# A change to a kernel

A Trainium2 kernel in raw Bass. Each change is traced through the code before it is run; then its result is given, and at the end why.

## The inputs

From the reference program:

~~~python
D_MODEL = 1024
BATCH = 1
SEQ = 256
DEPTH = 2
CHUNK = 64
HEAD_DIM = 64
ATTN_WIDTH = D_MODEL // 2
RWKV_WIDTH = D_MODEL - ATTN_WIDTH
N_Q_HEADS = ATTN_WIDTH // HEAD_DIM
N_KV_HEADS = 2
GQA_GROUP = N_Q_HEADS // N_KV_HEADS
KV_WIDTH = N_KV_HEADS * HEAD_DIM
WINDOW = 128
WINDOW_CHUNKS = WINDOW // CHUNK
N_RWKV_HEADS = RWKV_WIDTH // HEAD_DIM
DECAY_LORA = max(32, int(round(1.8 * D_MODEL ** 0.5 / 32)) * 32)
AAA_LORA = max(32, int(round(1.8 * D_MODEL ** 0.5 / 32)) * 32)
GATE_LORA = max(32, int(round(0.6 * D_MODEL ** 0.8 / 32)) * 32)
RWKV_LNX_EPS = 64e-5
PEER_HEADS = 8
PEER_TOPK = 16
N_SUBKEYS = 128
N_EXPERTS = N_SUBKEYS * N_SUBKEYS
PEER_HALF = 128
PEER_TOKEN_BLOCK = 128
PLE_DIM = 256
NORM_EPS = 1e-6
NEG_INF = -1e30
OFF_Q = 0
OFF_K = OFF_Q + ATTN_WIDTH
OFF_V = OFF_K + KV_WIDTH
OFF_RWKV = OFF_V + KV_WIDTH
RWKV_IN = 3 * RWKV_WIDTH + DECAY_LORA + AAA_LORA + GATE_LORA
IN_WIDTH = OFF_RWKV + RWKV_IN
kernel_name = "hybrid_swa_rwkv7_peer_block"
~~~

The reference program's inputs, by name, type and shape:

~~~text
x: float32 [1, 256, 1024]
p: float32 [2, 1, 256, 256]
norm_mix: float32 [2, 1024]
w_in: float32 [2, 1024, 2592]
b_in: float32 [2, 2592]
attn_sinks: float32 [2, 8]
attn_out_norm: float32 [2, 512]
rwkv_mu: float32 [2, 1824]
rwkv_w0: float32 [2, 512]
rwkv_w_up: float32 [2, 64, 512]
rwkv_a0: float32 [2, 512]
rwkv_a_up: float32 [2, 64, 512]
rwkv_g_up: float32 [2, 160, 512]
rwkv_k_k: float32 [2, 512]
rwkv_k_a: float32 [2, 512]
rwkv_r_k: float32 [2, 8, 64]
rwkv_lnx_w: float32 [2, 512]
rwkv_lnx_b: float32 [2, 512]
w_out: float32 [2, 1024, 1024]
norm_ffn: float32 [2, 1024]
peer_wq: float32 [2, 1024, 2048]
peer_keys: float32 [2, 2, 128, 128]
peer_u: float32 [2, 16384, 1024]
peer_v: float32 [2, 16384, 1024]
norm_ple: float32 [2, 1024]
ple_proj: float32 [2, 256, 1024]
ple_gate: float32 [2, 1024, 1024]
norm_final: float32 [1024]
~~~

## The kernel

This version passes the check below. Parts that the changes do not touch are left out, as marked.

~~~python
from contextlib import ExitStack
import numpy as np
import concourse.bass as bass
from concourse import mybir
F32 = mybir.dt.float32
F32R = mybir.dt.float32r
U32 = mybir.dt.uint32
ALU = mybir.AluOpType
ACT = mybir.ActivationFunctionType
AX = mybir.AxisListType
P = 128
DEPTH, SEQ, D = 2, 256, 1024
TB = SEQ // P
KT = D // P
CHUNK, HD, NH, NKV = 64, 64, 8, 2
NCHUNK = SEQ // CHUNK
EPS, LNX_EPS = 1e-6, 64e-5
EXP_MINUS_HALF = float(np.exp(-0.5))
SLOPES = [float(2.0 ** (-8.0 * (h + 1) / NH)) for h in range(NH)]
RW_TILES, IN_TILES = 15, 21
T_LORA, T_GATE, T_Q, T_K, T_V = 12, 13, 15, 19, 20
PH, TOPK, NSUB = 8, 16, 128
HC = 2 * PH
SLOTS = PH * TOPK
NQ = 4
QT = NSUB // NQ
HELD = 2 * QT
GROUP = 8
NGROUPS = SEQ // GROUP
A_FIRST, A_SECOND, A_TOP = 24, 40, 48
RING, SLABW = 4, 2048
S_IN, S_LORA, S_OUT, S_WQ, S_PEER, S_GATE, S_PLE, S_ALL = 0, 11, 12, 16, 24, 152, 156, 160
S_UV, S_VV = S_PEER + HELD // 2, S_PEER + HELD // 2 + HELD
U_ALL, V_ALL, U_PRE, V_PRE = 156, 155, 23, 22
C_GMIX, C_GFFN, C_GPLE, C_BIN, C_MU = 0, 8, 16, 24, 45
C_W0, C_A0, C_KK, C_KA, C_RK, C_LNW, C_LNB, C_AN, C_SINK, C_KEYS = 60, 64, 68, 72, 76, 80, 84, 88, 92, 100
NVEC = C_KEYS + 2 * NSUB
K_ID, K_ONES, K_PMASK, K_LMASK, K_RESET, K_DIST0, K_DIST1, K_IOTA, K_IOTA16 = 0, 128, 256, 512, 1280, 1536, 1664, 1920, 2048
NCONST = 2064
LEVELS = 6
def fills(layer, n):
    per_layer = S_ALL // RING - (1 if n % RING else 0)
    return layer * per_layer + n // RING + 1
class Tile:
    def __init__(self, layer, slab, part, count):
        self.layer, self.slab, self.part, self.count = layer, slab, part, count
def projection_tile(layer, stage, k):
    slab, u, v = {"in": (S_IN, 0, 0), "out": (S_OUT, 11, 10), "wq": (S_WQ, 15, 14), "ple": (S_GATE, U_PRE + NSUB, V_PRE + NSUB)}[stage]
    return Tile(layer, slab + k // 2, k % 2, layer * (V_ALL if k % 2 else U_ALL) + (v if k % 2 else u) + k // 2)
def hybrid_encoder(nc, x, w_slabs, peer_slabs, vecs, consts, p_t, g_final, out):
    with ExitStack() as ctx:
        def sem(name):
            return ctx.enter_context(nc.semaphore(name))
        first = (nc.sbuf_base + 31) // 32 * 8
        def place(name, at, shape, dt=F32):
            return nc.alloc_sbuf_tensor_at(name, [P] + shape, dt, offset=4 * (first + at))
        xres = place("xres", 0, [TB, D])
        hTh = place("hTh", 2048, [KT, SEQ], F32R)
        hTl = place("hTl", 4096, [KT, SEQ], F32R)
        ring = place("ring", 6144, [RING, SLABW])
        cst = place("cst", 14336, [NCONST])
        vec = place("vec", 16400, [DEPTH, NVEC])
# ... lines 63 to 65 left out
        M = 19424
        UH = place("UH", M, [2, D], F32R)
        UL = place("UL", M + 2048, [2, D], F32R)
        VH = place("VH", M + 4096, [2, D], F32R)
        VL = place("VL", M + 6144, [2, D], F32R)
        R = M + 8192
# ... lines 72 to 91 left out
        X = place("X", M + 4096, [TB * NH, P])
        XT = place("XT", M + 6144, [TB * NH, P])
        PX = place("PX", M + 8192, [TB * NH, P])
# ... lines 95 to 115 left out
        ST = place("ST", R + 20480, [2, 4, P])
# ... lines 117 to 120 left out
        GA = place("GA", R, [HELD, SEQ])
        WH = place("WH", R + 16384, [2, SEQ], F32R)
        WL = place("WL", R + 16896, [2, SEQ], F32R)
# ... lines 124 to 141 left out
        PS = ctx.enter_context(nc.psum_tensor("PS", [P, 8, 512], F32))
# ... lines 143 to 155 left out
        part_hi, part_lo, part_used = ((sem("u" + n), sem("v" + n)) for n in ("_hi", "_lo", "_used"))
# ... lines 157 to 177 left out
        hot2_made, hots_made, spread_ps, gated = (sem(n) for n in ("hot2_made", "hots_made", "spread_ps", "gated"))
        ga_ready, w_hi, w_lo, peer_ps = (sem(n) for n in ("ga_ready", "w_hi", "w_lo", "peer_ps"))
        sgm_ready, ple_sum = (sem(n) for n in ("sgm_ready", "ple_sum"))
        out_ready, out_done = sem("out_ready"), sem("out_done")
        dve_step, act_step, pool_step = sem("dve_step"), sem("act_step"), sem("pool_step")
        block = ctx.enter_context(nc.Block())
        def raw(slab, part):
            return ring[:, slab % RING, part * D:(part + 1) * D]
        high, low = (UH, VH), (UL, VL)
        u0 = [U_ALL * L + U_PRE for L in range(DEPTH)]
        v0 = [V_ALL * L + V_PRE for L in range(DEPTH)]
        @block.sync
        def _(sp):
            sp.dma_start(xres[:], x).then_inc(in_x, 16)
            sp.dma_start(cst[:], consts).then_inc(in_c, 16)
            sp.dma_start(vec[:], vecs).then_inc(in_v, 16)
            def load(layer, n, src):
                sp.dma_start(ring[:, n % RING, :], src).then_inc(filled[n % RING], 16)
            def wait_split(part, count):
                sp.wait_ge(part_lo[part], count)
            def wait_free(L, n):
                before, Lb = (n - RING, L) if n >= RING else (S_GATE + n if n else S_PLE, L - 1)
                if Lb < 0:
                    return
                if before == S_LORA:
                    sp.wait_ge(lora_ps, 3 * (Lb + 1))
                elif before == S_LORA - 1:
                    wait_split(0, projection_tile(Lb, "in", IN_TILES - 1).count + 1)
                elif before < S_PEER:
                    stage, k = ("in", before) if before < S_LORA else ("out", before - S_OUT) if before < S_WQ else ("wq", before - S_WQ)
                    wait_split(1, projection_tile(Lb, stage, 2 * k + 1).count + 1)
                elif before >= S_GATE:
                    wait_split(1, projection_tile(Lb, "ple", 2 * (before - S_GATE) + 1).count + 1)
                else:
                    wait_split(1, v0[L] + NSUB - 2 * (S_GATE - 1 - before))
            for L in range(DEPTH):
                for n in range(S_PEER + RING):
                    wait_free(L, n)
                    load(L, n, w_slabs[L, n] if n < S_PEER else peer_slabs[L, n - S_PEER])
                    if L == 0 and n == RING - 1:
                        sp.dma_start(praw[:], p_t).then_inc(in_p, 16)
                with sp.Fori(0, (S_UV - S_PEER) // RING) as i:
                    for j in range(RING):
                        wait_split(0, u0[L] + 2 * (RING * i + j) + 2)
                        load(L, j, peer_slabs[L, RING * i + (j + RING)])
                with sp.Fori(0, (S_VV - S_UV) // RING) as i:
                    for j in range(RING):
                        wait_split(1, v0[L] + RING * i + (j + 1))
                        load(L, j, peer_slabs[L, RING * i + (j + S_UV - S_PEER + RING)])
                with sp.Fori(0, (S_GATE - S_VV) // RING - 1) as i:
                    for j in range(RING):
                        wait_split(1, v0[L] + HELD + 2 * (RING * i + j) + 2)
                        load(L, j, peer_slabs[L, RING * i + (j + S_VV - S_PEER + RING)])
                for n in range(S_GATE, S_PLE + 1):
                    wait_free(L, n)
                    load(L, n, w_slabs[L, S_PEER + n - S_GATE])
            sp.wait_ge(ple_sum, DEPTH)
            sp.dma_start(gfin[:], g_final).then_inc(in_g, 16)
            sp.wait_ge(out_ready, TB)
            sp.dma_start(out, obuf[:]).then_inc(out_done, 16)
            sp.wait_ge(out_done, 16)
        @block.gpsimd
        def _(pool):
            pool.memset(zeros[:], 0.0).then_inc(zeros_made, 1)
            pool.wait_ge(in_c, 16)
            for L in range(DEPTH):
                for lv in range(LEVELS):
                    pool.wait_ge(prod_ready, 16 * (L + 1))
                    if lv >= 2:
                        pool.wait_ge(m_ps, 4 * LEVELS * L + 4 * (lv - 1))
                        pool.wait_ge(xm_ready, 4 * LEVELS * L + 4 * (lv - 1))
                    mask = cst[:, K_LMASK + lv * P:K_LMASK + (lv + 1) * P].unsqueeze(1).broadcast_to([P, 16, P])
                    pool.tensor_tensor(Mt[:, lv % 2], prods[:, :, 0:P], mask, ALU.mult).then_inc(mt_ready, 1)
        @block.scalar
        def _(act):
            steps = [0]
            def link(ins):
                steps[0] += 1
                ins.then_inc(act_step, 1)
                act.wait_ge(act_step, steps[0])
            def split(tile):
                if tile.count >= 2:
                    act.wait_ge(part_used[tile.part], tile.count - 1)
                act.wait_ge(filled[tile.slab % RING], 16 * fills(tile.layer, tile.slab))
                act.copy(high[tile.part][:, tile.count % 2], raw(tile.slab, tile.part)).then_inc(part_hi[tile.part], 1)
            def norm(r, xs_ready, gain):
                act.wait_ge(x_ready, xs_ready) if xs_ready else act.wait_ge(in_x, 16)
                for tb in range(TB):
                    act.activation(xn[:, tb], xres[:, tb], ACT.Square, accum_out=ssq[:, tb:tb + 1]).then_inc(sumsq, 1)
                act.wait_ge(mean_sq, r + 1)
                act.activation(rstd, ssq, ACT.Sqrt).then_inc(rms, 1)
                if gain is None:
                    return
                for k in range(KT):
                    act.wait_ge(xT_ps, 4 * r + k // 2 + 1)
                    act.activation(hTh[:, k], PS[:, k // 2, (k % 2) * SEQ:(k % 2 + 1) * SEQ], ACT.Identity, scale=gain[:, k:k + 1]).then_inc(hT_hi, 1)
            act.wait_ge(in_v, 16)
            for L in range(DEPTH):
                V = vec[:, L]
# ... lines 277 to 374 left out
                for n in range(8):
                    act.wait_ge(psc_ps, 8 * L + n + 1)
                    act.copy(sc[:, n // 4, 4 * (n % 4):4 * (n % 4) + 4], PS[:, n].rearrange("p (a b) -> p a b", a=4)).then_inc(psc_ready, 1)
                def split_tile(part, count, parity, place, half, fill):
                    act.wait_ge(part_used[part], count - 1)
                    act.wait_ge(filled[place], fill)
                    act.copy(high[part][:, parity], ring[:, place, half * D:(half + 1) * D]).then_inc(part_hi[part], 1)
                def gelu(place, j):
                    act.activation(GA[:, bass.ds(place, 1)], PS[:, 6 + j % 2:7 + j % 2, 0:SEQ], ACT.Gelu).then_inc(ga_ready, 1)
                def split_u(e0_8, j):
                    place = j // 2 % RING
                    split_tile(0, u0[L] + j + e0_8, (u0[L] + j) % 2, place, j % 2, 16 * fills(L, S_PEER + j // 2) + (16 // 8) * e0_8)
                def split_w(s, j):
                    act.wait_ge(part_used[1], v0[L] - 1 + s)
                    act.copy(WH[:, j % 2:j % 2 + 1], GA[:, bass.ds(s, 1)]).then_inc(w_hi, 1)
                split_u(0, 0)
                split_u(0, 1)
                for lo, hi in ((0, A_FIRST // 8), (A_FIRST // 8, A_SECOND // 8)):
                    with act.Fori(lo, hi) as i:
                        for j in range(8):
                            split_u(8 * i, j + 2)
                            gelu(8 * i + j, j)
                    tb = 0 if lo == 0 else 1
                    act.wait_ge(bd_ready, TB * L + tb + 1)
                    act.activation(slot[:, 2, tb], slot[:, 2, tb], ACT.Exp).then_inc(bexp_ready, 1)
                for e in range(A_SECOND, A_TOP):
                    split_u((e + 2) // 8 * 8, (e + 2) % 8)
                    gelu(e, e)
                act.wait_ge(slot_ps, L + 1)
                act.copy(sT[:, 0:2, 0:SEQ], PS[:, 4].rearrange("p (a b) -> p a b", a=2))
                act.copy(sT[:, 0:2, SEQ:], PS[:, 4].rearrange("p (a b) -> p a b", a=2)[:, :, 0:GROUP])
                act.copy(sT[:, 2, 0:SEQ], PS[:, 5, 0:SEQ])
                act.copy(sT[:, 2, SEQ:], PS[:, 5, 0:GROUP]).then_inc(slot_T, 1)
                with act.Fori(A_TOP // 8, HELD // 8 - 1) as i:
                    for j in range(8):
                        split_u(8 * i, j + 2)
                        gelu(8 * i + j, j)
                for j in range(6):
                    split_u(HELD - 8, j + 2)
                    gelu(HELD - 8 + j, j)
                def split_uv(i, j, part):
                    base = (u0[L] + HELD if part == 0 else v0[L]) + j
                    split_tile(part, RING * i + base, base % 2, j % RING, part, 16 * fills(L, S_UV + j) + 16 * i)
                def split_vv(i, j):
                    base = v0[L] + HELD + j
                    split_tile(1, 8 * i + base, base % 2, j // 2 % RING, j % 2, 16 * fills(L, S_VV + j // 2) + 16 * i)
                for j in range(2):
                    split_uv(0, j, 0)
                    gelu(HELD - 2 + j, j)
                split_uv(0, 0, 1)
                act.wait_ge(gated, NGROUPS * (NQ * L + 1))
                split_w(0, 0)
                def split_w_late(place, j):
                    act.wait_ge(part_used[1], v0[L] + HELD - 1 + place)
                    act.copy(WH[:, j % 2:j % 2 + 1], GA[:, bass.ds(place, 1)]).then_inc(w_hi, 1)
                def step(i, j):
                    s = RING * i + j
                    split_uv(i, j + 1, 1)
                    split_uv(i, j + 2, 0)
                    act.wait_ge(w_lo, NSUB * L + 1 + s)
                    gelu(s, j)
                    act.wait_ge(gated, NGROUPS * NQ * L + NGROUPS + 1 + s)
                    split_w(s + 1, j + 1)
                with act.Fori(0, HELD // RING - 1) as i:
                    for j in range(RING):
                        step(i, j)
                for s in range(HELD - RING, HELD):
                    if s < HELD - 1:
                        split_uv(s // RING, s % RING + 1, 1)
                    else:
                        split_vv(0, 0)
                    if s < HELD - 2:
                        split_uv(s // RING, s % RING + 2, 0)
                    else:
                        act.wait_ge(part_used[0], u0[L] + HELD + s + 1)
                    act.wait_ge(w_lo, NSUB * L + 1 + s)
                    gelu(s, s)
                    act.wait_ge(gated, NGROUPS * NQ * L + NGROUPS + 1 + s)
                    if s < HELD - 1:
                        split_w(s + 1, s + 1)
                    else:
                        split_w_late(0, 0)
                for lo, hi in ((0, QT // 8), (QT // 8, HELD // 8 - 1)):
                    with act.Fori(lo, hi) as i:
                        for j in range(8):
                            split_vv(i, j + 1)
                            if lo == 0:
                                act.wait_ge(gated, NGROUPS * (NQ * L + 3) + 1 + 8 * i + j)
                            split_w_late(8 * i + (j + 1), j + 1)
                for j in range(7):
# ... lines 465 to 477 left out
        def _(dve):
            steps = [0]
            def link(ins):
                steps[0] += 1
                ins.then_inc(dve_step, 1)
                dve.wait_ge(dve_step, steps[0])
            def mean_square(r):
                dve.wait_ge(sumsq, TB * (r + 1))
                dve.tensor_scalar(ssq, ssq, 1.0 / D, EPS, ALU.mult, ALU.add).then_inc(mean_sq, 1)
                dve.wait_ge(rms, r + 1)
                link(dve.reciprocal(rstd, rstd))
            def split(tile):
                dve.wait_ge(part_hi[tile.part], tile.count + 1)
                dve.tensor_tensor(low[tile.part][:, tile.count % 2], raw(tile.slab, tile.part),
                                  high[tile.part][:, tile.count % 2].bitcast(F32), ALU.subtract).then_inc(part_lo[tile.part], 1)
            def norm(r, gain):
                mean_square(r)
                for tb in range(TB):
                    dve.tensor_scalar(xn[:, tb], xres[:, tb], rstd[:, tb:tb + 1], None, ALU.mult).then_inc(xn_ready, 1)
                for k in range(KT):
                    dve.wait_ge(hT_hi, KT * r + k // 2 * 2 + 2)
                    dve.scalar_tensor_tensor(hTl[:, k], PS[:, k // 2, (k % 2) * SEQ:(k % 2 + 1) * SEQ], gain[:, k:k + 1],
                                             hTh[:, k].bitcast(F32), ALU.mult, ALU.subtract).then_inc(hT_lo, 1)
            def bc(col, n):
                return col.unsqueeze(2).broadcast_to([P, col.shape[1], n])
# ... lines 503 to 505 left out
            for L in range(DEPTH):
                V = vec[:, L]
# ... lines 508 to 510 left out
                if L == 0:
                    dve.wait_ge(p_hi, 1)
                    dve.tensor_tensor(pTl[:], praw[:], pTh[:].bitcast(F32), ALU.subtract).then_inc(p_lo, 1)
                dve.tensor_scalar(bq8, V[:, C_BIN + T_Q:C_BIN + T_K], HD ** -0.5, None, ALU.mult).then_inc(bq_ready, 1)
                dve.memset(fpad[:, :, 0:1], 0.0).then_inc(dve_step, 1)
                steps[0] += 1
                dve.wait_ge(dve_step, steps[0])
                for m in range(RW_TILES):
                    split(projection_tile(L, "in", m + 4))
                    dve.wait_ge(in_evac, IN_TILES * L + m + 1)
                    link(dve.tensor_tensor(fm[:, m], fpad[:, m, 0:SEQ], fpad[:, m, 1:SEQ + 1], ALU.subtract))
                    ins = dve.scalar_tensor_tensor(fm[:, m], fm[:, m], V[:, C_MU + m:C_MU + m + 1], fpad[:, m, 1:SEQ + 1], ALU.mult, ALU.add)
                ins.then_inc(mixed, 1)
# ... lines 524 to 526 left out
                for tb in range(TB):
# ... lines 528 to 539 left out
                    dve.tensor_scalar(anm[:, c], amax[:, c], -1.0, None, ALU.mult)
                    dve.tensor_tensor(asink[:, c], sinks, amax[:, c], ALU.subtract).then_inc(nm_ready, 1)
                for tb in range(TB):
                    c = slice(tb * NH, (tb + 1) * NH)
# ... lines 544 to 570 left out
                dve.wait_ge(csum_ready, 2 * L + 1)
                dve.tensor_tensor(cprev[:], csum[:], sw[:], ALU.subtract).then_inc(csum_ready, 1)
                dve.wait_ge(kss_ps, L + 1)
                dve.tensor_scalar(rnorm[:], PS[:, 6:8].rearrange("p a (b c) -> p (a b) c", b=2), 1e-24, None, ALU.max).then_inc(kss_max, 1)
# ... lines 575 to 661 left out
                dve.wait_ge(yTr_hi, L + 1)
                dve.tensor_tensor(hTl[:, 4:8], ytmp[:], hTh[:, 4:8].bitcast(F32), ALU.subtract).then_inc(yTr_ready, 1)
                for k in range(4, KT):
                    split(projection_tile(L, "out", k))
                dve.wait_ge(part_used[1], projection_tile(L, "out", KT - 1).count + 1)
                for n in range(4):
                    s = slice((n % 2) * 512, (n % 2 + 1) * 512)
                    ins = dve.tensor_tensor(xres[:, n // 2, s], xres[:, n // 2, s], PS[:, n], ALU.add)
                ins.then_inc(x_ready, 1)
                dve.wait_ge(x_ready, 3 * L + 1)
                for k in range(4):
                    split(projection_tile(L, "wq", k))
                norm(3 * L + 1, V[:, C_GFFN:C_GFFN + KT])
                for k in range(4, HC):
                    split(projection_tile(L, "wq", k))
                tiles = [0]
                def split_tile(part, count, parity, place, half):
                    dve.wait_ge(part_hi[part], count + 1)
                    dve.tensor_tensor(low[part][:, parity], ring[:, place, half * D:(half + 1) * D],
                                      high[part][:, parity].bitcast(F32), ALU.subtract).then_inc(part_lo[part], 1)
                def split_u(e, j):
                    split_tile(0, u0[L] + e, (u0[L] + j) % 2, j // 2 % RING, j % 2)
                def next_u(n=1):
                    for _ in range(n):
                        split_u(tiles[0], tiles[0] % 8)
                        tiles[0] += 1
                next_u(2)
                def top16(rows, n, values, vals, idx, scratch=None):
                    for r in range(rows):
                        ins = dve.max(vals[:, r, 0:8], values(r))
                    link(ins)
                    for r in range(rows):
                        dve.max_index(idx[:, r, 0:8], vals[:, r, 0:8], values(r))
                        ins = dve.match_replace(values(r), vals[:, r, 0:8], values(r), -3.0e38)
                        if r % 4 == 3:
                            next_u()
                    link(ins)
                    for r in range(rows):
                        ins = dve.max(vals[:, r, 8:16], values(r))
                    link(ins)
                    for r in range(rows):
                        ins = dve.max_index(idx[:, r, 8:16], vals[:, r, 8:16], values(r))
                    link(ins)
                for tb in range(TB):
                    dve.wait_ge(psc_ready, 8 * L + 4 * (tb + 1))
                    top16(HC, NSUB, lambda r: sc[:, tb, r], topv, topi)
                    link(dve.tensor_copy(topf[:], topi[:]))
                    tv = topv[:].rearrange("p (h c) k -> p h c k", c=2)
# ... lines 710 to 712 left out
                                           tv[:, :, 1].unsqueeze(2).broadcast_to([P, PH, TOPK, TOPK]), ALU.add))
                    top16(PH, TOPK * TOPK, lambda r: cand[:, r], bestv, bestc)
                    bflat = bestc[:].rearrange("p a b -> p (a b)")
                    dve.tensor_scalar(bestd[:, 0], bflat, 4, None, ALU.logical_shift_right)
                    link(dve.tensor_scalar(bestd[:, 1], bflat, 15, None, ALU.bitwise_and))
                    link(dve.tensor_copy(bestf[:].rearrange("p c a b -> p c (a b)"), bestd[:]))
                    for c in range(2):
                        link(dve.tensor_tensor(onehot[:], bestf[:, c].unsqueeze(3).broadcast_to([P, PH, TOPK, TOPK]),
                                               iota16.unsqueeze(1).unsqueeze(1).broadcast_to([P, PH, TOPK, TOPK]), ALU.is_equal))
                        link(dve.tensor_tensor(picked[:], onehot[:], tf[:, :, c].unsqueeze(2).broadcast_to([P, PH, TOPK, TOPK]), ALU.mult))
                        link(dve.tensor_reduce(slot[:, c, tb].rearrange("p (a b) -> p a b", a=PH), picked[:], AX.X, ALU.add))
                    s3 = slot[:, 2, tb].rearrange("p (a b) -> p a b", a=PH)
                    next_u((A_SECOND if tb else A_FIRST) - tiles[0])
                    dve.tensor_tensor(s3, bestv[:], bestv[:, :, 0:1].broadcast_to([P, PH, TOPK]), ALU.subtract).then_inc(bd_ready, 1)
                    next_u(2)
                    dve.wait_ge(bexp_ready, TB * L + tb + 1)
                    link(dve.tensor_reduce(gsum, s3, AX.X, ALU.add))
                    link(dve.reciprocal(gsum, gsum))
                    dve.tensor_tensor(s3, s3, bc(gsum, TOPK), ALU.mult).then_inc(slot_ready, 1)
                next_u(A_TOP + 2 - tiles[0])
                dve.wait_ge(slot_T, L + 1)
                g0 = NGROUPS * NQ * L
                def one_hots(g, group, b, chunk, wait=True):
                    if wait:
                        dve.wait_ge(spread_ps, g0 - 1 + g)
                    def column(c, n):
                        return sT[:, c, bass.ds(GROUP * group, GROUP)].unsqueeze(2).broadcast_to([P, GROUP, n])
                    dve.tensor_tensor(hot2[:, b], iota[:, QT * chunk:QT * (chunk + 1)].unsqueeze(1).broadcast_to([P, GROUP, QT]),
                                      column(1, QT), ALU.is_equal).then_inc(hot2_made, 1)
                    dve.tensor_tensor(hot1[:, b], iota.unsqueeze(1).broadcast_to([P, GROUP, NSUB]), column(0, NSUB), ALU.is_equal)
                    dve.wait_ge(hot2_made, g0 + 1 + g)
                    dve.tensor_tensor(hot2[:, b], hot2[:, b], column(2, QT), ALU.mult).then_inc(hots_made, 1)
                def apply_gates(g, group, b, chunk):
                    dve.wait_ge(spread_ps, g0 + 1 + g)
                    acts = GA[:, chunk % 2 * QT:chunk % 2 * QT + QT, bass.ds(GROUP * group, GROUP)]
                    dve.tensor_tensor(acts, acts, PS[:, 4 + b, 0:GROUP * QT].rearrange("p (t i) -> p i t", t=GROUP), ALU.mult).then_inc(gated, 1)
                def split_w(s, place, j):
                    dve.wait_ge(w_hi, NSUB * L + 1 + s)
                    dve.tensor_tensor(WL[:, j % 2:j % 2 + 1], GA[:, bass.ds(place, 1)], WH[:, j % 2:j % 2 + 1].bitcast(F32), ALU.subtract).then_inc(w_lo, 1)
                def split_uv(s, j, part):
                    base = u0[L] + HELD if part == 0 else v0[L]
                    split_tile(part, base + s, (base + j) % 2, j % RING, part)
                def split_vv(n, j):
                    split_tile(1, v0[L] + HELD + n, (v0[L] + j) % 2, j // 2 % RING, j % 2)
                one_hots(0, 0, 0, 0, bool(L))
                def first_chunk(r, j):
                    one_hots(2 * r + 1, 2 * r + 1, 1, 0)
                    apply_gates(2 * r, 2 * r, 0, 0)
                    if isinstance(r, int) and r >= HELD - A_TOP - 2:
                        split_uv(r - (HELD - A_TOP - 2), r % 2, 0)
                    else:
                        split_u(A_TOP + 2 + r, (j + 2) % 8)
                    one_hots(2 * r + 2, 2 * r + 2, 0, 1 if isinstance(r, int) and r == HELD - A_TOP - 1 else 0)
                    apply_gates(2 * r + 1, 2 * r + 1, 1, 0)
                dve.wait_ge(ga_ready, NSUB * L + QT)
                with dve.Fori(0, (HELD - A_TOP) // 8 - 1) as i:
                    for j in range(8):
                        first_chunk(8 * i + j, j)
                for j in range(8):
                    first_chunk(HELD - A_TOP - 8 + j, j)
                split_uv(0, 0, 1)
                split_w(0, 0, 0)
                def step(s, j, group, chunk, last=False):
                    split_uv(s + 1, j + 1, 1)
                    one_hots(s + (NGROUPS + 1), group + 1, (j + 1) % 2, chunk + last)
                    apply_gates(s + NGROUPS, group, j % 2, chunk)
                    if not isinstance(s, int) or s < HELD - 2:
                        split_uv(s + 2, j + 2, 0)
                    split_w(s + 1, s + 1, j + 1)
                for chunk in (1, 2):
                    s0 = QT * (chunk - 1)
                    dve.wait_ge(ga_ready, NSUB * L + QT * (chunk + 1))
                    with dve.Fori(0, QT // RING - 1) as i:
                        for j in range(RING):
                            step(RING * i + (j + s0), j, RING * i + j, chunk)
                    if chunk == 1:
                        for j in range(QT - RING, QT):
                            step(j, j, j, 1, j == QT - 1)
                for s in range(HELD - RING, HELD):
                    if s < HELD - 1:
                        step(s, s % RING, s % QT, 2)
                    else:
                        split_vv(0, 0)
                        one_hots(s + NGROUPS + 1, s % QT + 1, 0, 3)
                        apply_gates(s + NGROUPS, s % QT, 1, 2)
                        split_w(s + 1, 0, 0)
                dve.wait_ge(ga_ready, NSUB * (L + 1))
                def last_chunk(n, j, last=False):
                    split_vv(n + 1, j + 1)
                    if not last:
                        one_hots(n + (HELD + NGROUPS + 1), n + 1, (j + 1) % 2, 3)
                    apply_gates(n + (HELD + NGROUPS), n, j % 2, 3)
                    split_w(n + (HELD + 1), n + 1, j + 1)
                with dve.Fori(0, QT // 8 - 1) as i:
                    for j in range(8):
                        last_chunk(8 * i + j, j)
                for j in range(8):
                    last_chunk(QT - 8 + j, j, j == 7)
                with dve.Fori(QT // 8, HELD // 8 - 1) as i:
                    for j in range(8):
                        split_vv(8 * i + (j + 1), j + 1)
                        split_w(8 * i + (j + HELD + 1), 8 * i + (j + 1), j + 1)
                for j in range(7):
                    split_vv(HELD - 8 + j + 1, j + 1)
                    split_w(NSUB - 8 + j + 1, HELD - 8 + j + 1, j + 1)
                for k in range(4):
                    split(projection_tile(L, "ple", k))
# ... lines 820 to 842 left out
        def _(pe):
            mm = pe.matmul
            def norm(r):
                pe.wait_ge(xn_ready, TB * (r + 1))
                for k in range(KT):
                    for tb in range(TB):
                        ins = pe.transpose(PS[:, k // 2, (k % 2) * SEQ + tb * P:(k % 2) * SEQ + (tb + 1) * P], xn[:, tb, k * P:(k + 1) * P], ident)
                    if k % 2:
                        ins.then_inc(xT_ps, 1)
                pe.wait_ge(hT_lo, KT * (r + 1))
            def channel_rows(tile, dst):
                pe.wait_ge(part_lo[tile.part], tile.count + 1)
                b, n = tile.count % 2, 0
                for k in range(KT):
                    ks = slice(k * P, (k + 1) * P)
                    for w, h in ((high, hTh), (high, hTl), (low, hTh)):
                        ins = mm(dst, w[tile.part][:, b, ks], h[:, k], start=n == 0, stop=n == 3 * KT - 1)
                        n += 1
                ins.then_inc(part_used[tile.part], 1)
            def token_rows(L, stage, k0, hi, lo, ktiles, bank0):
                for k in range(ktiles):
                    tile = projection_tile(L, stage, k0 + k)
                    pe.wait_ge(part_lo[tile.part], tile.count + 1)
                    b = tile.count % 2
                    for tb in range(TB):
                        for c, (h, w) in enumerate(((hi, high), (hi, low), (lo, high))):
                            for s in range(2):
                                ins = mm(PS[:, bank0 + 2 * tb + s], h[:, k, tb * P:(tb + 1) * P], w[tile.part][:, b, s * 512:(s + 1) * 512],
                                         start=k == 0 and c == 0, stop=k == ktiles - 1 and c == 2)
                    ins.then_inc(part_used[tile.part], 1)
            pe.wait_ge(in_c, 16)
            pe.wait_ge(zeros_made, 1)
            for L in range(DEPTH):
                V = vec[:, L]
# ... lines 877 to 980 left out
                for c in range(NCHUNK):
# ... lines 982 to 997 left out
                    if c < NCHUNK - 1:
                        for h in range(NH):
                            hr = slice(64 * (h % 2), 64 * (h % 2) + 64)
                            dst = PS[hr, 3, (h // 2) * HD:(h // 2 + 1) * HD]
                            mm(dst, btok[rows, tb, h * HD:(h + 1) * HD], sa[rows, h * HD:(h + 1) * HD], start=True, stop=False)
                            ins = mm(dst, ktok[rows, tb, h * HD:(h + 1) * HD], vtok[rows, tb, h * HD:(h + 1) * HD], start=False, stop=True)
                        ins.then_inc(st_ps, 1)
                    if c:
                        pe.wait_ge(y_ready, NCHUNK * L + c)
                    for t in range(4):
                        if c:
                            mm(PS[rows, 2, t * P:(t + 1) * P], ar[:, t, tb, 1, cols], ST[:, (c - 1) % 2, t], start=True, stop=False)
                        for h in (2 * t, 2 * t + 1):
                            dst = PS[rows, 2, h * HD:(h + 1) * HD]
                            mm(dst, prods[:, tb * NH + h, 128 + o:128 + o + 64], sa[:, h * HD:(h + 1) * HD], start=c == 0, stop=False)
                            ins = mm(dst, prods[:, tb * NH + h, 384 + o:384 + o + 64], vtok[:, tb, h * HD:(h + 1) * HD], start=False, stop=c == 0 or h % 2 == 1)
                    ins.then_inc(y_ps, 1)
                pe.wait_ge(yn_ready, L + 1)
# ... lines 1016 to 1027 left out
                for n in range(8):
                    for j in range(4):
                        hc = 4 * (n % 4) + j
                        keys = V[:, C_KEYS + (hc % 2) * NSUB:C_KEYS + (hc % 2 + 1) * NSUB]
                        ins = mm(PS[:, n, j * P:(j + 1) * P], qT[:, hc, (n // 4) * P:(n // 4 + 1) * P], keys, start=True, stop=True)
                    ins.then_inc(psc_ps, 1)
                pe.wait_ge(psc_ready, 8 * (L + 1))
                for n in range(4):
                    mm(PS[:, n], zeros[:], cst[:, 0:512], start=True, stop=False, skip_group_check=True)
                g0 = NGROUPS * NQ * L
                def hidden(e, j):
                    pe.wait_ge(part_lo[0], u0[L] + 1 + e)
                    if L or not isinstance(e, int) or e > 1:
                        pe.wait_ge(ga_ready, NSUB * L - 1 + e)
                    b, n = (u0[L] + j) % 2, 0
                    for k in range(KT):
                        ks = slice(k * P, (k + 1) * P)
                        for u, h in ((UH, hTh), (UH, hTl), (UL, hTh)):
                            ins = mm(PS[:, 6 + j % 2, 0:SEQ], u[:, b, ks], h[:, k], start=n == 0, stop=n == 3 * KT - 1)
                            n += 1
                    ins.then_inc(part_used[0], 1)
                def spread(g, b):
                    pe.wait_ge(hots_made, g0 + 1 + g)
                    if L or not isinstance(g, int) or g:
                        pe.wait_ge(gated, g0 - 1 + g)
                    for t in range(GROUP):
                        ins = mm(PS[:, 4 + b, t * QT:(t + 1) * QT], hot1[:, b, t], hot2[:, b, t], start=True, stop=True)
                    ins.then_inc(spread_ps, 1)
                def spend(e, j):
                    pe.wait_ge(part_lo[1], v0[L] + 1 + e)
                    pe.wait_ge(w_lo, NSUB * L + 1 + e)
                    b = (v0[L] + j) % 2
                    for tb in range(TB):
                        for w, v in ((WH, VH), (WH, VL), (WL, VH)):
                            for s in range(2):
                                ins = mm(PS[:, 2 * tb + s], w[:, j % 2, tb * P:(tb + 1) * P], v[:, b, s * 512:(s + 1) * 512],
                                         start=False, stop=False, skip_group_check=True)
                    ins.then_inc(part_used[1], 1)
                for e in range(4):
                    hidden(e, e)
                with pe.Fori(1, A_TOP // 4) as i:
                    for j in range(4):
                        hidden(4 * i + j, j)
                pe.wait_ge(slot_ready, TB * (L + 1))
                for c in range(3):
                    for tb in range(TB):
                        at = (c % 2) * SEQ + tb * P
                        ins = pe.transpose(PS[:, 4 + c // 2, at:at + P], slot[:, c, tb], ident)
                ins.then_inc(slot_ps, 1)
                for r in range(2):
                    hidden(A_TOP + r, r)
                    spread(2 * r, 0)
                    spread(2 * r + 1, 1)
                with pe.Fori(1, (HELD - A_TOP) // 2) as i:
                    for j in range(2):
                        hidden(2 * i + (j + A_TOP), j)
                        spread(4 * i + 2 * j, 0)
                        spread(4 * i + (2 * j + 1), 1)
                with pe.Fori(0, HELD // 4) as i:
                    for j in range(4):
                        spread(4 * i + (j + NGROUPS), j % 2)
                        hidden(4 * i + (j + HELD), j)
                        spend(4 * i + j, j)
                with pe.Fori(HELD // 4, (HELD + QT) // 4) as i:
                    for j in range(4):
                        spread(4 * i + (j + NGROUPS), j % 2)
                        spend(4 * i + j, j)
                with pe.Fori((HELD + QT) // 4, NSUB // 4) as i:
                    for j in range(4):
                        spend(4 * i + j, j)
                for n in range(4):
                    ins = mm(PS[:, n], zeros[:], cst[:, 0:512], start=False, stop=True, skip_group_check=True)
                ins.then_inc(peer_ps, 1)
                norm(3 * L + 2)
# ... lines 1102 to 1105 left out
def shape_constants():
# ... lines 1107 to 1118 left out
    for k0, q0, nk in ((K_DIST0, 0, P), (K_DIST1, P, 2 * P)):
        q, key = q0 + i[:, None], np.arange(nk)[None, :]
        back = q // CHUNK - key // CHUNK
        c[:, k0:k0 + nk] = np.where((back >= 0) & (back <= 1), np.abs(q - key), 1e33)
    c[:, K_IOTA:K_IOTA + NSUB] = i[None, :]
    c[:, K_IOTA16:K_IOTA16 + TOPK] = np.arange(TOPK)[None, :]
    return c
def lay_out(a):
    f = np.float32
    A, RW = 768, 1824
    w_in, b_in = np.asarray(a["w_in"]), np.asarray(a["b_in"])
    q_order = np.concatenate([np.concatenate([np.arange(HD) + HD * t, np.arange(HD) + HD * (t + 4)]) for t in range(4)])
    def in_tiles(m):
        pad = np.zeros(m.shape[:-1] + (RW_TILES * P - RW,), f)
        return np.concatenate([m[..., A:A + RW], pad, m[..., q_order], m[..., 512:A]], -1)
    def column_slabs(w):
        n = w.shape[1] // P
        s = w.reshape(KT, P, n, P).transpose(2, 1, 0, 3).reshape(n, P, D)
        if n % 2:
            s = np.concatenate([s, np.zeros((1, P, D), f)])
        return s.reshape(-1, 2, P, D).transpose(0, 2, 1, 3).reshape(-1, P, SLABW)
    def row_slabs(w):
        return w.reshape(-1, 2, P, D).transpose(0, 2, 1, 3).reshape(-1, P, SLABW)
    def cols(v):
        return v.reshape(-1, P).T
    slabs, vecs, peer = [], [], []
    for L in range(DEPTH):
# ... lines 1146 to 1156 left out
        vecs.append(np.concatenate(v, 1))
        u = g("peer_u").reshape(NSUB, NSUB, KT, P).transpose(1, 3, 2, 0).reshape(NSUB, P, D)
        t = g("peer_v").reshape(NSUB, NSUB, D).transpose(1, 0, 2)
        pairs = lambda m: m.reshape(-1, 2, P, D).transpose(0, 2, 1, 3).reshape(-1, P, SLABW)
        peer.append(np.concatenate([pairs(u[:HELD]), np.concatenate([u[HELD:], t[:HELD]], 2), pairs(t[HELD:])]))
# ... lines 1162 to 1171 left out
def kernel(**inputs):
# ... lines 1173 to 1176 left out
    for name, v in lay_out(inputs).items():
        v = np.ascontiguousarray(v)
        arrays[f"in_{name}"] = v
        args.append(nc.dram_tensor(f"in_{name}", v.shape, mybir.dt.from_np(v.dtype), kind="ExternalInput").ap())
    out = nc.dram_tensor("out", (P, TB, D), F32, kind="ExternalOutput").ap()
# ... lines 1182 to 1185 left out
~~~

## The check

Each version is built for the chip and then run in the instruction-level simulator with its race detector on. The run must end, and the outputs must be finite and agree with the reference within bounds. A version can fail by a data race, a semaphore race, a deadlock, NaN or inf, wrong values, a read of memory that it has not written, or a refusal by the build. The simulator fills memory that was never written with NaN and refuses most reads of bytes that still belong to an earlier tile.

## Change 1, to the kernel above

~~~diff
--- before.py
+++ after.py
@@ -27,7 +27,7 @@
 HELD = 2 * QT
 GROUP = 8
 NGROUPS = SEQ // GROUP
-A_FIRST, A_SECOND, A_TOP = 24, 40, 48
+A_FIRST, A_SECOND, A_TOP = 16, 28, 32
 RING, SLABW = 4, 2048
 S_IN, S_LORA, S_OUT, S_WQ, S_PEER, S_GATE, S_PLE, S_ALL = 0, 11, 12, 16, 24, 152, 156, 160
 S_UV, S_VV = S_PEER + HELD // 2, S_PEER + HELD // 2 + HELD
@@ -248,6 +248,16 @@
                         pool.wait_ge(xm_ready, 4 * LEVELS * L + 4 * (lv - 1))
                     mask = cst[:, K_LMASK + lv * P:K_LMASK + (lv + 1) * P].unsqueeze(1).broadcast_to([P, 16, P])
                     pool.tensor_tensor(Mt[:, lv % 2], prods[:, :, 0:P], mask, ALU.mult).then_inc(mt_ready, 1)
+                def split_u(e, half, place, j):
+                    pool.wait_ge(part_hi[0], u0[L] + 1 + e)
+                    b = (u0[L] + j) % 2
+                    pool.tensor_tensor(UL[:, b], ring[:, place, half * D:(half + 1) * D], UH[:, b].bitcast(F32), ALU.subtract).then_inc(part_lo[0], 1)
+                with pool.Fori(0, HELD // 8) as i:
+                    for j in range(8):
+                        split_u(8 * i + j, j % 2, j // 2 % RING, j)
+                with pool.Fori(0, (NSUB - HELD) // RING) as i:
+                    for j in range(RING):
+                        split_u(RING * i + (j + HELD), 0, j, j)
         @block.scalar
         def _(act):
             steps = [0]
@@ -389,15 +399,21 @@
                     act.copy(WH[:, j % 2:j % 2 + 1], GA[:, bass.ds(s, 1)]).then_inc(w_hi, 1)
                 split_u(0, 0)
                 split_u(0, 1)
-                for lo, hi in ((0, A_FIRST // 8), (A_FIRST // 8, A_SECOND // 8)):
-                    with act.Fori(lo, hi) as i:
-                        for j in range(8):
-                            split_u(8 * i, j + 2)
-                            gelu(8 * i + j, j)
-                    tb = 0 if lo == 0 else 1
+                def exponentials(tb):
                     act.wait_ge(bd_ready, TB * L + tb + 1)
                     act.activation(slot[:, 2, tb], slot[:, 2, tb], ACT.Exp).then_inc(bexp_ready, 1)
-                for e in range(A_SECOND, A_TOP):
+                with act.Fori(0, A_FIRST // 8) as i:
+                    for j in range(8):
+                        split_u(8 * i, j + 2)
+                        gelu(8 * i + j, j)
+                exponentials(0)
+                with act.Fori(A_FIRST // 8, A_SECOND // 8) as i:
+                    for j in range(8):
+                        split_u(8 * i, j + 2)
+                        gelu(8 * i + j, j)
+                for e in range(A_SECOND // 8 * 8, A_TOP):
+                    if e == A_SECOND:
+                        exponentials(1)
                     split_u((e + 2) // 8 * 8, (e + 2) % 8)
                     gelu(e, e)
                 act.wait_ge(slot_ps, L + 1)
@@ -413,6 +429,8 @@
                     split_u(HELD - 8, j + 2)
                     gelu(HELD - 8 + j, j)
                 def split_uv(i, j, part):
+                    if part:
+                        act.wait_ge(part_lo[0], u0[L] + HELD + 1 + RING * i + j)
                     base = (u0[L] + HELD if part == 0 else v0[L]) + j
                     split_tile(part, RING * i + base, base % 2, j % RING, part, 16 * fills(L, S_UV + j) + 16 * i)
                 def split_vv(i, j):
@@ -429,9 +447,9 @@
                     act.copy(WH[:, j % 2:j % 2 + 1], GA[:, bass.ds(place, 1)]).then_inc(w_hi, 1)
                 def step(i, j):
                     s = RING * i + j
+                    act.wait_ge(w_lo, NSUB * L + 1 + s)
                     split_uv(i, j + 1, 1)
                     split_uv(i, j + 2, 0)
-                    act.wait_ge(w_lo, NSUB * L + 1 + s)
                     gelu(s, j)
                     act.wait_ge(gated, NGROUPS * NQ * L + NGROUPS + 1 + s)
                     split_w(s + 1, j + 1)
@@ -674,18 +692,10 @@
                 norm(3 * L + 1, V[:, C_GFFN:C_GFFN + KT])
                 for k in range(4, HC):
                     split(projection_tile(L, "wq", k))
-                tiles = [0]
                 def split_tile(part, count, parity, place, half):
                     dve.wait_ge(part_hi[part], count + 1)
                     dve.tensor_tensor(low[part][:, parity], ring[:, place, half * D:(half + 1) * D],
                                       high[part][:, parity].bitcast(F32), ALU.subtract).then_inc(part_lo[part], 1)
-                def split_u(e, j):
-                    split_tile(0, u0[L] + e, (u0[L] + j) % 2, j // 2 % RING, j % 2)
-                def next_u(n=1):
-                    for _ in range(n):
-                        split_u(tiles[0], tiles[0] % 8)
-                        tiles[0] += 1
-                next_u(2)
                 def top16(rows, n, values, vals, idx, scratch=None):
                     for r in range(rows):
                         ins = dve.max(vals[:, r, 0:8], values(r))
@@ -693,8 +703,6 @@
                     for r in range(rows):
                         dve.max_index(idx[:, r, 0:8], vals[:, r, 0:8], values(r))
                         ins = dve.match_replace(values(r), vals[:, r, 0:8], values(r), -3.0e38)
-                        if r % 4 == 3:
-                            next_u()
                     link(ins)
                     for r in range(rows):
                         ins = dve.max(vals[:, r, 8:16], values(r))
@@ -722,14 +730,11 @@
                         link(dve.tensor_tensor(picked[:], onehot[:], tf[:, :, c].unsqueeze(2).broadcast_to([P, PH, TOPK, TOPK]), ALU.mult))
                         link(dve.tensor_reduce(slot[:, c, tb].rearrange("p (a b) -> p a b", a=PH), picked[:], AX.X, ALU.add))
                     s3 = slot[:, 2, tb].rearrange("p (a b) -> p a b", a=PH)
-                    next_u((A_SECOND if tb else A_FIRST) - tiles[0])
                     dve.tensor_tensor(s3, bestv[:], bestv[:, :, 0:1].broadcast_to([P, PH, TOPK]), ALU.subtract).then_inc(bd_ready, 1)
-                    next_u(2)
                     dve.wait_ge(bexp_ready, TB * L + tb + 1)
                     link(dve.tensor_reduce(gsum, s3, AX.X, ALU.add))
                     link(dve.reciprocal(gsum, gsum))
                     dve.tensor_tensor(s3, s3, bc(gsum, TOPK), ALU.mult).then_inc(slot_ready, 1)
-                next_u(A_TOP + 2 - tiles[0])
                 dve.wait_ge(slot_T, L + 1)
                 g0 = NGROUPS * NQ * L
                 def one_hots(g, group, b, chunk, wait=True):
@@ -749,35 +754,26 @@
                 def split_w(s, place, j):
                     dve.wait_ge(w_hi, NSUB * L + 1 + s)
                     dve.tensor_tensor(WL[:, j % 2:j % 2 + 1], GA[:, bass.ds(place, 1)], WH[:, j % 2:j % 2 + 1].bitcast(F32), ALU.subtract).then_inc(w_lo, 1)
-                def split_uv(s, j, part):
-                    base = u0[L] + HELD if part == 0 else v0[L]
-                    split_tile(part, base + s, (base + j) % 2, j % RING, part)
+                def split_v(s, j):
+                    split_tile(1, v0[L] + s, (v0[L] + j) % 2, j % RING, 1)
                 def split_vv(n, j):
                     split_tile(1, v0[L] + HELD + n, (v0[L] + j) % 2, j // 2 % RING, j % 2)
                 one_hots(0, 0, 0, 0, bool(L))
-                def first_chunk(r, j):
-                    one_hots(2 * r + 1, 2 * r + 1, 1, 0)
-                    apply_gates(2 * r, 2 * r, 0, 0)
-                    if isinstance(r, int) and r >= HELD - A_TOP - 2:
-                        split_uv(r - (HELD - A_TOP - 2), r % 2, 0)
-                    else:
-                        split_u(A_TOP + 2 + r, (j + 2) % 8)
-                    one_hots(2 * r + 2, 2 * r + 2, 0, 1 if isinstance(r, int) and r == HELD - A_TOP - 1 else 0)
-                    apply_gates(2 * r + 1, 2 * r + 1, 1, 0)
                 dve.wait_ge(ga_ready, NSUB * L + QT)
-                with dve.Fori(0, (HELD - A_TOP) // 8 - 1) as i:
-                    for j in range(8):
-                        first_chunk(8 * i + j, j)
-                for j in range(8):
-                    first_chunk(HELD - A_TOP - 8 + j, j)
-                split_uv(0, 0, 1)
+                def first_chunk(g, b, last=False):
+                    one_hots(g + 1, g + 1, (b + 1) % 2, int(last))
+                    apply_gates(g, g, b, 0)
+                with dve.Fori(0, NGROUPS // 2 - 1) as i:
+                    for b in range(2):
+                        first_chunk(2 * i + b, b)
+                for b in range(2):
+                    first_chunk(NGROUPS - 2 + b, b, b == 1)
+                split_v(0, 0)
                 split_w(0, 0, 0)
                 def step(s, j, group, chunk, last=False):
-                    split_uv(s + 1, j + 1, 1)
+                    split_v(s + 1, j + 1)
                     one_hots(s + (NGROUPS + 1), group + 1, (j + 1) % 2, chunk + last)
                     apply_gates(s + NGROUPS, group, j % 2, chunk)
-                    if not isinstance(s, int) or s < HELD - 2:
-                        split_uv(s + 2, j + 2, 0)
                     split_w(s + 1, s + 1, j + 1)
                 for chunk in (1, 2):
                     s0 = QT * (chunk - 1)
@@ -1076,13 +1072,11 @@
                 ins.then_inc(slot_ps, 1)
                 for r in range(2):
                     hidden(A_TOP + r, r)
-                    spread(2 * r, 0)
-                    spread(2 * r + 1, 1)
+                    spread(r, r)
                 with pe.Fori(1, (HELD - A_TOP) // 2) as i:
                     for j in range(2):
                         hidden(2 * i + (j + A_TOP), j)
-                        spread(4 * i + 2 * j, 0)
-                        spread(4 * i + (2 * j + 1), 1)
+                        spread(2 * i + j, j)
                 with pe.Fori(0, HELD // 4) as i:
                     for j in range(4):
                         spread(4 * i + (j + NGROUPS), j % 2)
~~~

### Trace

1. The diff, hunk by hunk.
 - Constants: `A_FIRST, A_SECOND, A_TOP` go from 24, 40, 48 to 16, 28, 32.
 - GpSimd: new `split_u` in two loops. It reads `ring` and `UH`, writes `UL`, waits `part_hi[0]`, increments `part_lo[0]`.
 - ScalarE: the first GELU loops are regrouped and `exponentials(tb)` is factored out.
 - ScalarE `split_uv`: a V copy now first waits `part_lo[0]`.
 - ScalarE `step`: the `w_lo` wait moves ahead of both copies.
 - VectorE: all peer U splits (`next_u`, `split_u`, part 0 of `split_uv`) are removed. `split_uv` for V becomes `split_v`, and `first_chunk` handles one group per call.
 - TensorE: one `spread` per `hidden` in the first chunk.

2. GpSimd indices. `Fori(0, HELD // 8)` gives 8 trips of 8, e = 0..63, with place `j // 2 % RING` and half `j % 2`. For e = 13, i=1 and j=5: slab 6, place 2, half 1, which is right. The second loop has (128-64)/4 = 16 trips of 4, e = 64..127, place j, half 0. The UV slabs start at S_UV = 24+32 = 56, and 56 % 4 = 0, so U tile 64 is in place 0. The last is e = 4*15+3+64 = 127, place 3. Parity `(u0[L] + j) % 2` equals (u0+e) % 2 because 8i, 4i and 64 are even; u0 = 23, then 179.

3. Operands. `ring`, `UH` and `UL` are SBUF, two [128,1024] inputs and an equal output. The Trainium skill's PSUM page forbids GpSimd only PSUM, and none is touched. The output dtype is F32R, as with VectorE's split; the Trainium skill does not say anything special for F32R on this engine. No GpSimd instruction reads what another one wrote here.

4. Can UL or UH be overwritten too early? ScalarE's copy of tile e waits `part_used[part] >= count - 1`, so TensorE has finished tile e-2. GpSimd then waits `part_hi[0] >= u0 + 1 + e` before writing `UL[:, b]`. TensorE used e-2 only after `part_lo[0]`, so GpSimd's earlier read of UH had also completed. The visibility of the DMA data passes through ScalarE's `filled` wait. Both buffers are ordered.

5. Two engines now increment `part_lo[0]`: can the counts mix? VectorE's last increment before the peer stage belongs to the last part-0 wq tile, u0-1. If GpSimd could increment first, TensorE's wait for that tile might be met falsely. ScalarE reaches `split_u(0, 0)` only after `act.wait_ge(psc_ps, 8 * L + n + 1)` for n = 7. Those key matmuls use `qT`; the wq lines between are left out, but `psc_ps` is TensorE's increment after the wq products that make `qT`. Thus the old increment precedes GpSimd's first.
 At the other end, VectorE's first ple split follows `dve.wait_ge(ga_ready, NSUB * (L + 1))`. GELU 127 comes after `act.wait_ge(part_used[0], u0[L] + HELD + s + 1)` with s = 63, so `hidden(127)` has run, and it waited for `part_lo[0]` at u0+128. All GpSimd increments are in by then. The two writers hand over cleanly.

6. SP's reload of the ring. In the UU slabs it waits `wait_split(0, u0[L] + 2 * (RING * i + j) + 2)`: for slab 0, u0+2, both low halves made. In UV slabs it waits only the V count, v0+s+1. VectorE formerly ordered U low before V low; now could a slab be replaced while GpSimd reads U? ScalarE waits `part_lo[0] >= u0[L] + HELD + 1 + RING * i + j` before the V high copy, and VectorE's low waits on that copy. For s = 0 this is u0+65, exactly U tile 64; at s = 63 it is u0+128. That new line closes the gap.

7. Does that wait hang? Before `split_uv(0, 0, 1)`, ScalarE has issued U tiles 64 and 65. In `step` s it asks for U tile 64+s+1, whose high copy was made in step s-1. GpSimd waits only for `part_hi`, so it advances. At s = 62 it needs tile 127, copied at s = 61.
 The moved `w_lo` wait at step s wants VectorE's `split_w(s)`, made in VectorE step s-1 from V tile s and `w_hi` s+1, both issued by ScalarE in step s-1. At s = 0 it needs `split_v(0, 0)` and `split_w(0, 0, 0)`, after ScalarE's initial copies. No cycle appears.

8. ScalarE's regrouped loop. The Fori loops run e = 0..15 and 16..23; the Python loop starts at 28//8*8 = 24 and ends at 31, with `exponentials(1)` at e = 28. The copies lead by two: at e = 24 tile 26, at e = 31 tile 33. Each `part_used` wait covers the GELU's hidden tile: copying tile e+2 waits for u0+e+1. The later Fori begins at 32//8 = 4, copying tile 34; it ends at 55, then 56..61, then 62 and 63. Coverage is complete. VectorE, free of U, reaches `bd_ready` without needing ScalarE's progress, so the exponentials cannot block.

9. TensorE's first chunk. `hidden` runs 0..31, then the slot transposes, then `hidden(32), spread(0,0)`, `hidden(33), spread(1,1)`, and Fori(1,16) gives hidden 34..63 with spread 2..31. That is 32 spreads. VectorE's `first_chunk` does g = 0..29 in 15 trips, then 30 and 31; the last makes `one_hots(32, 32, 0, 1)`, using the wrapped columns of `sT`. `one_hots(g+1)` waits `spread_ps >= g0 + g`, so buffer (b+1)%2 was consumed by spread g-1. `spread(2)` waits gated g0+1, after group 0's gates. Banks 4 and 5 alternate safely, and GA rows 0..31 are ready through `ga_ready` 32.

10. Removed waits. `next_u(2)` before `top16` waited `part_hi[0]` at u0+2, which implied all eight `psc` matmuls and copies were done. Now tb = 0 begins at `psc_ready >= 8 * L + 4`, while TensorE may still run n = 4..7 on `qT` and ScalarE may still fill `sc[:, 1]`. Does `top16` touch those? For tb = 0 it reads and replaces `sc[:, 0]`, filled by copies 0..3; `sc[:, 1]` has its own wait for 8. The scratch `cand`, `onehot`, `picked` would conflict if laid over `qT` or `sc[:, 1]`; those placements are left out, so no fault can be rested on them.
 For VectorE's work after `slot_T`, the later `next_u` waits up to tile 33 are implied by ScalarE's issue of `slot_T` after its GELUs. A smaller `A_TOP` only moves the slot barrier ahead of GA rows 32..47, so scratch laid over upper GA would be safer.

11. Deadlock at chunk turns: VectorE waits `ga_ready` 96 before chunk 2. GELU 95 is ScalarE step 31; it needs w_lo for 31 (VectorE step 30), U97's copy and `hidden(95)`, whose preceding `spread(63)` uses one-hots made in VectorE step 30. All lie before the wait.

12. Weighing. No certain fault appears in the printed lines. The riskiest new access is GpSimd's read of the U half in UV slabs against SP's reload, closed by ScalarE's `act.wait_ge(part_lo[0], ...)` in `split_uv`. The leftover doubts are the unseen scratch placement of step 10 and the F32R output on GpSimd. The forecast is that the version passes.

Verdict before the run: it passes the check (chance of passing: 78 in 100).

### Result

The version passed the check.

## Why change 1 passed

A near version failed with a data race:

~~~text
RaceCondition: Single-core race (core 0)
WRITE(ring_52) without proper synchronization with prior op READ(ring_52) which is Pool instruction #77, but this WRITE is only synchronized with Pool instructions through #76. The current op is SDMA packets on HWDGE queue of SP (qSPDynamicHW) engines 0,1,2,3,4,5,6,7,8,9,10,11,12,13,14,15 (#64 on engine 0).
Prior Instruction I-721 :  PL TensorTensor wait:S[u_hi]>=R[Pool_tmp_718] out=[dt.float32r@UL_59_set+1024:[[2048, 128], [1, 1024]]] in=[dt.float32@ring_52_set:[[8192, 128], [1, 1024]], dt.float32@UH_58_set+1024:[[2048, 128], [1, 1024]]] op=AluOpType.subtract  update:S[u_lo]++1
[cut]
~~~

From that version to this one:

~~~diff
--- before.py
+++ after.py
@@ -430,4 +430,6 @@
                     gelu(HELD - 8 + j, j)
                 def split_uv(i, j, part):
+                    if part:
+                        act.wait_ge(part_lo[0], u0[L] + HELD + 1 + RING * i + j)
                     base = (u0[L] + HELD if part == 0 else v0[L]) + j
                     split_tile(part, RING * i + base, base % 2, j % RING, part, 16 * fills(L, S_UV + j) + 16 * i)
~~~

The easiest place to break is the reload of a UV slab, which holds a U half and a V half. SP reloads its place after `wait_split(1, v0[L] + RING * i + (j + 1))`, a count of V tiles only. Before the change VectorE made the low parts of both halves, U first. Now GpSimd reads the U half, and nothing in the V count speaks of GpSimd.

The added `act.wait_ge(part_lo[0], u0[L] + HELD + 1 + RING * i + j)` restores the link: GpSimd's subtraction, ScalarE's V copy, VectorE's V low half, SP's reload. For the first slab it asks for u0+65, for the last u0+128, each exactly that slab's U tile.

The near version lacks only this wait. Its message names an SP write to `ring` against a Pool TensorTensor that reads `ring` at offset 0 and `UH` at +1024 and increments `u_lo`. That fits `split_u(RING * i + (j + HELD), 0, j, j)` at j = 0. The first GpSimd loop's j = 0 has the same addresses, but its reload waits on `part_lo[0]`, so a UV tile is the likely one; the message gives no tile number.

The rule, from the code and the message: the waits or drains ahead of a buffer's reload must together cover every engine that reads it.

The trace in hindsight. The forecast was right. Step 6 decided it: it found the V-only reload count and the line that closes it; the near version's race confirms this. Its u0+65 and u0+128 recount correctly.

Step 8 is false where it says VectorE "reaches `bd_ready` without needing ScalarE's progress". VectorE waits `psc_ready`, and before the second `bd_ready` it waits `bexp_ready` at TB * L + 1, both ScalarE's increments. No cycle follows, since the copies and `exponentials(0)` come earlier in ScalarE's order.

Steps 5 and 10 rested partly on left-out lines: the wq products and the scratch placement. The pass settles the scratch placement and the F32R output on GpSimd for the checker; a chip was not run.

To carry over. When one engine takes over part of the reads of a DMA-filled buffer, check for every reload that its semaphore wait still implies the new reader has finished, above all where a slab mixes data whose readers are counted by different semaphores.
